# A change to a kernel

A Trainium2 kernel in raw Bass. Each change is traced through the code before it is run; then its result is given, and at the end why.

## The inputs

From the reference program:

~~~python
D_MODEL = 1024
BATCH = 1
SEQ = 256
DEPTH = 2
N_A = DEPTH // 2
N_B = DEPTH - N_A
POOL_WINDOWS = (2, 4, 8, 16)
POOL_GROUP = D_MODEL // len(POOL_WINDOWS)
N_HEADS = 16
HEAD_DIM = 64
N_KV_GROUPS = 4
HEADS_PER_GROUP = N_HEADS // N_KV_GROUPS
CMP_STRIDE = 16
CMP_LEN = 2 * CMP_STRIDE
CMP_HIDDEN = 128
SLC_BLOCK = 64
N_SELECT = 16
WINDOW = 512
Q_BLOCK = 64
N_BRANCH = 3
ROPE_THETA = 500000.0
ROT_DIM = HEAD_DIM // 4
D_FF = 2816
CONV_W = 3
PLE_DIM = 256
EPS = 1e-6
NEG = -1e30
FORCE_SCORE = 1e4
GRID_W = 64
CTX_LEN = 256
N_MOD = 6
SSD_HEADS = 16
SSD_HEAD_DIM = 64
SSD_INNER = SSD_HEADS * SSD_HEAD_DIM
SSD_GROUPS = 4
SSD_STATE = 128
SSD_CONV = 5
SSD_CHUNK = 128
SSD_BC = SSD_GROUPS * SSD_STATE
SSD_CONV_DIM = SSD_INNER + 2 * SSD_BC
SSD_STATE_COLS = SSD_CONV_DIM + 2 * SSD_HEADS
CF_CH = 1024
CF_KERNEL = 31
AB_IN = SSD_INNER + SSD_STATE_COLS + 2 * CF_CH
AB_OUT = SSD_INNER + CF_CH
HG_HEADS = 8
HG_DK = 128
HG_DV = D_MODEL // HG_HEADS
HG_KEY = HG_HEADS * HG_DK
def setup_inputs(seed=0):
    out = dict(first_inputs(seed))
    for name, value in second_inputs(seed + 1).items():
        if name != "x":
            out[name + "_2"] = value
    return out
def setup_inputs(seed=0):
    import zlib
    import numpy as np
    out = dict(_drawn_inputs(seed))
    spreads = {}
    factors = {'cmp_pos_k': 4.206,
     'cf_dw_b_2': 3.074,
     'cf_ln_b_2': 3.688,
     'hg_lb_2': 19.452,
     'norm_kv': 2.987,
     'ssd_conv_b_2': 3.086}
    for name, (base, spread) in spreads.items():
        noise = np.random.default_rng([zlib.crc32(name.encode()), seed]).standard_normal(out[name].shape)
        drawn = base * np.exp(spread * noise) if base else spread * noise
        out[name] = jnp.asarray(drawn.astype(out[name].dtype))
    for name, factor in factors.items():
        out[name] = (out[name] * factor).astype(out[name].dtype)
    return out
~~~

## The kernel

This version passes the check below. Parts that the changes do not touch are left out, as marked.

~~~python
from contextlib import ExitStack, contextmanager
import numpy as np
import concourse.bass as bass
from concourse import mybir
F32 = mybir.dt.float32
F32R = mybir.dt.float32r
BF16 = mybir.dt.bfloat16
I32 = mybir.dt.int32
U32 = mybir.dt.uint32
ALU = mybir.AluOpType
ACT = mybir.ActivationFunctionType
AX = mybir.AxisListType
P = 128
# ... lines 14 to 16 left out
T2 = 2 * T
EPS = 1e-6
NEG = -1e30
# ... lines 20 to 23 left out
HEADS, HD, GROUPS = 16, 64, 4
# ... lines 25 to 33 left out
def stage_semaphores(nc, stage, *names):
    sems = [nc.alloc_semaphore(f"{stage}_{n}") for n in names]
    yield sems
    nc.clear_and_free_semaphores(sems)
    nc.all_engine_barrier(sem_only=True)
# ... lines 39 to 44 left out
        self.ps = ctx.enter_context(nc.psum_tensor("ps", [P, 8, 512], F32))
# ... lines 46 to 55 left out
    def refill(self, sp, first, count, used, per=1, mult=1, base=0):
        count = max(0, min(count, self.n_slots - RING - first))
# ... lines 58 to 72 left out
        at = n % RING
# ... lines 74 to 78 left out
    squared, summed, rooted, _ = sems
# ... lines 80 to 84 left out
    squared, summed, _, _ = sems
    for t in range(KD):
        pe.wait_ge(squared, t + 1)
        mm = pe.matmul(k.ps[:, NORM_BANK, 0:n], k.ones[:, :], k.sq[:, t, 0:n], start=(t == 0), stop=(t == KD - 1))
    mm.then_inc(summed, 1)
def norm_vector(k, dve, sems, x, h, gain, n):
    _, _, rooted, normed = sems
# ... lines 92 to 99 left out
    k.ones = k.sb("ones", [P, P])
    k.ident = k.sb("ident", [P, P])
# ... lines 102 to 108 left out
        def _(sp):
            for to, of in loads:
                sp.dma_start(to, of).then_inc(loaded, 16)
            k.prefill(sp)
            sp.wait_ge(loaded, 16 * len(loads))
        @block.gpsimd
        def _(pool):
            pool.memset(k.ones[:, :], 1.0)
            pool.memset(k.eps[:, :], EPS)
            pool.memset(k.ident[:, :], 0.0).then_inc(cleared, 1)
            pool.wait_ge(cleared, 1)
            pool.affine_select(out=k.ident[:, :], in_=k.ident[:, :], compare_op=ALU.not_equal, fill=1.0,
                               base=0, pattern=[[-1, P]], channel_multiplier=1)
# ... lines 122 to 134 left out
            def _(sp):
                sp.dma_start(rcount[:, :, :], rcount_in).then_inc(loaded, 16)
                k.refill(sp, first, 2, mixed, mult=4)
            @block.scalar
            def _(act):
                norm_scalar(k, act, norm, x, T)
# ... lines 141 to 196 left out
        with stage_semaphores(nc, name, *NORM_SEMS, "rounded", "h_split", "used", "w_rounded", "w_split", "based", "conved", "gated",
                              "made", "hid_rounded", "hidden", "summed_down") as sems, \
# ... lines 199 to 202 left out
            def _(sp):
                k.refill(sp, first, 2 * (KF + DOWN_PAIRS), w_split, per=2)
            def matmul(pe, out, q, half, t, xt, start, stop):
                w = (w_hi[:, q % WB, half, t, :], w_lo[:, q % WB, half, t, :])
                return product_of_parts(pe, out, w, xt, start, stop)
# ... lines 208 to 314 left out
            def _(sp):
                sp.dma_start(pt[:, :, :], p_in).then_inc(loaded, 16)
                k.refill(sp, proj_slots, 2, projected, mult=4)
                k.refill(sp, gate_slots, KD, product)
# ... lines 319 to 348 left out
            def _(dve):
                norm_vector(k, dve, norm, x, k.h[:, :, 0:T], gain, T)
                for m in range(KD):
                    dve.wait_ge(gated, m + 1)
                    dve.wait_ge(kept, m + 1)
                    dve.tensor_tensor(proj[:, m, :], proj[:, m, :], gate[:, m % 2, :], ALU.mult).then_inc(applied, 1)
                    dve.drain()
                    dve.tensor_tensor(x[:, m, :], x[:, m, :], proj[:, m, :], ALU.add)
# ... lines 357 to 433 left out
                def _(sp):
                    for to, of in ((posf[:, :], pos), (small[:, :], cmp_small_in), (masks[:, :], masks_in),
                                   (gate_w[:, :, :], gate_w_in)):
                        sp.dma_start(to, of).then_inc(loaded, 16)
                    sp.wait_ge(norm[1], 1)
                    sp.dma_start(w1[:, :, :, :], cmp_w1_in).then_inc(w1_loaded, 16)
                    k.refill(sp, first, NK + NV + PAIRS, used)
                @block.gpsimd
                def _(pool):
                    pool.memset(vc[:, :, :], 0.0)
                    pool.memset(sc[:, :, :, :], 0.0)
                    pool.tensor_copy(ident_b[:, :], k.ident[:, :])
                    pool.wait_ge(loaded, 16 * LOADS)
                    pool.tensor_copy(mask_b[:, :], masks[:, 0:P])
                    pool.tensor_copy(cmask_b[:, :, :].rearrange("p q c -> p (q c)"), masks[:, P:P + 2 * NCMP])
                    pool.drain()
                    pool.sem_inc(cleared, 1)
# ... lines 451 to 807 left out
def linear_residual(k, name, first, inp, n, x, x_cols, modulated):
    nc = k.nc
    cond, bias, mods, weights, gains = modulated
    BANKS, MOD_BANK, TURN_BANK = 6, 6, 7
    with nc.sbuf_tensor(f"{name}_cond", [P, KD, MOD_CG], F32) as padded, nc.sbuf_tensor(f"{name}_rows", [P, MOD_RUN], F32) as rows, \
            stage_semaphores(nc, name, "product", "added", "mod_ready", "mod_used", "mod_taken", "mod_turned") as sems, \
            nc.Block(name=name, no_gpsimd_drain=True) as block:
        product, added, mod_ready, mod_used, mod_taken, mod_turned = sems
        PER = 1 + MOD_PER
        @block.sync
        def _(sp):
            for m in range(KD):
                for i in range(PER):
                    at = first + m * PER + i
                    if i < 2:
                        sp.wait_ge(mod_used if i else product, m + 1)
                    sp.dma_start(k.ring[:, at % RING], k.weights[at + RING]).then_inc(k.landed[at % RING], 16)
        @block.scalar
        def _(act):
            act.activation(padded[:, :, 0:2], cond, ACT.Silu).then_inc(mod_ready, 1)
            act.wait_ge(mod_used, KD)
            act.copy(rows[:, :], k.ps[:, MOD_BANK, :]).then_inc(mod_taken, 1)
# ... lines 830 to 846 left out
        def _(dve):
            dve.memset(padded[:, :, 2:], 0.0).then_inc(mod_ready, 1)
            for m in range(KD):
                dve.wait_ge(product, m + 1)
                dve.tensor_tensor(x[:, m, x_cols], k.ps[:, m % BANKS, 0:n], x[:, m, x_cols], ALU.add).then_inc(added, 1)
            dve.wait_ge(mod_turned, 1)
            mod_keep(k, dve, 0, TURN_BANK, bias, mods, weights, gains)
# ... lines 854 to 888 left out
    at = {}
    def put(name, arr):
        at[name] = (sum(c.shape[1] for c in cl), arr.shape[1])
# ... lines 892 to 911 left out
def first_block_shape_constants():
# ... lines 913 to 917 left out
    rope = np.zeros((P, 3 + P), np.float32)
# ... lines 919 to 938 left out
TT = T2 // P
SH, SP_, SG, SN = 16, 64, 4, 128
SREP = SH // SG
XBC = (SH * SP_ + 2 * SG * SN) // P
XS_TILES = SH * SP_ // P
SCONV, CFK = 5, 31
GRID = 64
ROWS = T // GRID
GH, GC = 8, 64
# ... lines 948 to 954 stand in the diff
def final_norm(k, x, gain, name):
    nc = k.nc
    with stage_semaphores(nc, name, *NORM_SEMS) as norm, nc.Block(name=name, no_gpsimd_drain=True) as block:
        @block.scalar
        def _(act):
            norm_scalar(k, act, norm, x, T)
        @block.tensor
        def _(pe):
            norm_tensor(k, pe, norm, T)
        @block.vector
        def _(dve):
            norm_vector(k, dve, norm, x, x, gain, T)
MOD_CG, MOD_RUN = 32, 512
# ... lines 968 to 974 left out
        at = j * MOD_RUN
        if at % D == 0:
            of = w(at // D)
        mm = pe.matmul(k.ps[j * MOD_CG:(j + 1) * MOD_CG, bank, :], padded[:, t, :], of[:, at % D:at % D + MOD_RUN],
                       start=(t == 0), stop=(t == KD - 1))
# ... lines 980 to 982 left out
        mm = pe.transpose(k.ps[:, bank, q * P:(q + 1) * P], rows[:, q * P:(q + 1) * P], k.ident[:, :])
# ... lines 984 to 988 left out
        of = k.ps[:, bank, q * P:(q + 1) * P].rearrange("p (j r) -> p j r", r=MOD_CG)[:, :, 0:2]
        b = bias[:, layer * N_MOD * KD:(layer + 1) * N_MOD * KD][:, tiles].unsqueeze(2).broadcast_to([P, P // MOD_CG, 2])
        last = dve.tensor_tensor(mods[:, layer, tiles, :], of, b, ALU.add)
    for which, scale in ((0, 1), (1, 4)):
# ... lines 993 to 1021 left out
    of = ap[:, t, j * T:(j + 1) * T]
    return of.rearrange("p (w r) -> p r w", r=ROWS) if by_column and j else of
def token_order(k, t, j, by_column):
    of = k.h[:, t, j * T:(j + 1) * T]
# ... lines 1026 to 1032 left out
def mod_norm_high(k, act, shift, made, h_hi, rounded, by_column=False):
    for t in range(KD):
        for j in range(SEGS):
            act.wait_ge(made, t * SEGS + j + 1)
            act.activation(segment(h_hi, t, j, by_column), token_order(k, t, j, by_column), ACT.Identity,
                           bias=shift[:, t, j:j + 1]).then_inc(rounded, 1)
def mod_norm_split(k, dve, norm, x, gain, shift, made, rounded, h_hi, h_lo, h_split, by_column=False):
# ... lines 1040 to 1042 left out
    for t in range(KD + 1):
        if t < KD:
            for j in range(SEGS):
                own = slice(j * T, (j + 1) * T)
# ... lines 1047 to 1054 left out
def cf_order():
    return [CFK // 2] + [j for j in range(CFK) if j != CFK // 2]
def tap_parts(of, to, j):
    s = j - CFK // 2
    lo, hi = max(0, -s), max(0, s)
    for rows in (1, ROWS):
        w = T // rows
        part = slice(0, T) if rows == 1 else slice(T, T2)
        yield (to[:, part].rearrange("p (r w) -> p r w", r=rows)[:, :, lo:w - hi],
               of[:, part].rearrange("p (r w) -> p r w", r=rows)[:, :, lo + s:w - hi + s])
def even_in(k, x, col, gain, shift, zs, xbc, dt, late_u, cond, padded, mod_bias, mods, weights, gains):
# ... lines 1066 to 1077 left out
    ftaps = col("cf_taps").rearrange("p (t j) -> p t j", j=CFK + 1)
    u, cf = k.sq, k.h
    keep = zs[:, KD - 2:, :]
    with ExitStack() as local:
# ... lines 1082 to 1088 left out
        scaled = (k.root, k.rstd)
        with stage_semaphores(nc, "even_in", *NORM_SEMS, "made", "rounded", "h_split", "used", "w_rounded", "w_split",
                              "gated", "freed", "based", "conved", "u_made", "dt_across", "dt_shifted", "dt_product",
                              "tap_scaled", "tap_added", "mod_used", "mod_taken", "mod_turned", "mod_kept", "mod_ready") as sems, \
                nc.Block(name="even_in", no_gpsimd_drain=True) as block:
            norm, (made, rounded, h_split, used, w_rounded, w_split, gated, freed, based, conved, u_made, dt_across, dt_shifted, dt_product,
                   tap_scaled, tap_added, mod_used, mod_taken, mod_turned, mod_kept, mod_ready) = sems[:4], sems[4:]
# ... lines 1096 to 1102 stand in the diff
            def whole(step, after):
                ends = first_mod + [MOD_LATE * KD]
                return [p for p in range(MOD_LATE) if 0 <= step - after < NM and ends[step - after] < (p + 1) * KD <= ends[step - after + 1]]
            @block.sync
# ... lines 1107 to 1249 left out
            def _(dve):
# ... lines 1251 to 1284 left out
                def step_logs():
                    dve.wait_ge(dt_product, 1)
                    bias = col("dt_bias").unsqueeze(1).broadcast_to([P, TT, 32])
# ... lines 1288 to 1313 left out
                for m in range(XBC):
# ... lines 1315 to 1330 left out
                    dve.sem_inc(freed, 1)
                    take_taps(share - share // 2)
def ssd(k, col, tri, dt, late_u, zs, xbc):
    nc = k.nc
    spare = k.sq[:, :, :].rearrange("p a b -> p (a b)")
    b_tok = spare[:, 0:TT * SG * SN].rearrange("p (t f) -> p t f", t=TT)
    states = spare[:, TT * SG * SN:].rearrange("p (d f) -> p d f", d=2)
    y = xbc[:, 0:XS_TILES, :]
    bf, cf_ = xbc[:, XS_TILES:XS_TILES + SG, :], xbc[:, XS_TILES + SG:, :]
    GW = SREP * SP_
    cf, ftaps = k.h, col("cf_taps").rearrange("p (t j) -> p t j", j=CFK + 1)
# ... lines 1342 to 1350 stand in the diff
            return act.activation(cf[:, m, :], of, ACT.Identity, scale=ftaps[:, m, j:j + 1], bias=ftaps[:, m, CFK:CFK + 1])
# ... lines 1352 to 1358 stand in the diff
        def sb(name, shape, dtype=F32):
            return local.enter_context(nc.sbuf_tensor(name, shape, dtype))
        xs_tok = sb("xs_tok", [P, TT, SH * SP_])
        la = sb("la", [P, TT, 2, SH])
        never = sb("never", [P, 2, P], BF16)
        ident_b = sb("ident_half", [P, P], BF16)
        acum = sb("acum", [P, TT, 2, SH])
        aneg = sb("aneg", [P, 2 * SH])
        nacum = sb("nacum", [P, TT, 2, SH])
        to_end = sb("to_end", [P, TT, 2, SH])
        cdec = sb("cdec", [P, TT, 2, SH])
        pick_head = sb("pick_head", [P, 2, SH], F32R)
# ... lines 1371 to 1508 stand in the diff
                        pe.matmul(k.ps[:, u % 2, h * P:(h + 1) * P], pick, ac_t[:, c, :], start=False, stop=True, skip_group_check=True)
                        if s:
                            pe.matmul(k.ps[:, 2 + u % 2, h * P:(h + 1) * P], pick, ac_t[:, c, :], start=True, stop=True)
                    if u >= 2:
                        pe.wait_ge(mixed, u - 1)
                    pe.matmul(k.ps[:, 4 + u % 2, 0:P], bf[:, g, c * P:(c + 1) * P], cf_[:, g, c * P:(c + 1) * P],
                              start=True, stop=True).then_inc(rows, 1)
                def back(u):
# ... lines 1517 to 1528 left out
                    if s:
                        pe.wait_ge(added, u - 2 * SG + 1)
                        for h in range(SREP):
                            hh = g * SREP + h
                            pe.matmul(places(h), states[:, d, hh * SP_:(hh + 1) * SP_], ce[:, u % 2, h, :],
                                      start=False, stop=True, skip_group_check=True)
# ... lines 1535 to 1562 stand in the diff
                        pool.wait_ge(summed, (i - 1) * SG)
                    pool.wait_ge(xdt_made, i + 1)
                    pool.tensor_tensor(heads(xw[:, i % 2, :]), heads(xdt[:, i % 2, :]),
                                       to_end[:, c, d, :].unsqueeze(2).broadcast_to([P, SH, SP_]), ALU.mult).then_inc(xw_made, 1)
                def fade(u):
                    s, d, c, g = units[u]
                    pool.wait_ge(summed, u + 1)
# ... lines 1570 to 1585 stand in the diff
                    s, d, c, _ = units[i * SG]
                    if i >= 2:
                        dve.wait_ge(summed, (i - 1) * SG)
                    dve.tensor_tensor(heads(xdt[:, i % 2, :]), heads(xs_tok[:, c, :]),
                                      dt4[:, c, d, :].unsqueeze(2).broadcast_to([P, SH, SP_]), ALU.mult).then_inc(xdt_made, 1)
                def front(u):
                    s, d, c, g = units[u]
                    dve.wait_ge(expd, u + 1)
                    if s:
                        dve.tensor_tensor(ce[:, u % 2], ce[:, u % 2], cf_[:, g, c * P:(c + 1) * P].unsqueeze(1).broadcast_to([P, SREP, P]),
                                          ALU.mult)
                    dve.tensor_tensor(seg[:, u % 2], seg[:, u % 2],
                                      k.ps[:, 4 + u % 2, 0:P].unsqueeze(1).broadcast_to([P, SREP, P]), ALU.mult).then_inc(mixed, 1)
# ... lines 1599 to 1606 stand in the diff
                    elif s < TT - 1:
                        dve.wait_ge(faded, u - 2 * SG + 1)
                        ad = dve.tensor_tensor(st, st, k.ps[:, 6 + u % 2, GW:2 * GW], ALU.add)
                    ad.then_inc(added, 1)
                def gate(u):
# ... lines 1612 to 1620 stand in the diff
                        back(u - 1)
                        if u - 1 >= NU - SG:
                            dve.drain()
# ... lines 1624 to 1647 left out
            def _(sp):
                sp.dma_start(late[0], late[1]).then_inc(late_landed, 16)
                k.refill(sp, first, NS, w_split, mult=2)
                sp.wait_ge(late_landed, 16)
# ... lines 1652 to 1785 left out
def moe(k, x, segs, gain, shift, gate, router_w, router_b, slot_number, tok_number, hbm, name):
# ... lines 1787 to 1791 left out
    with ExitStack() as local:
# ... lines 1793 to 1797 left out
        late = sb("late", [P, tt_n, EXPERTS])
# ... lines 1799 to 1801 left out
        with nc.sbuf_tensor(f"{name}_token_rows", [P, tt_n, D], F32) as rows:
# ... lines 1803 to 1821 left out
                              "turned", "kept", "rows_stored") as sems, nc.Block(name=f"{name}_route", no_gpsimd_drain=True) as block:
# ... lines 1823 to 1825 left out
            def _(sp):
                for tt in range(tt_n):
                    sp.wait_ge(kept, 2 * tt + 2)
                    sp.dma_start(rows_hbm[tt * P:(tt + 1) * P, :], rows[:, tt, :]).then_inc(rows_stored, 16)
                sp.wait_ge(rows_stored, 16 * tt_n)
# ... lines 1831 to 1856 left out
            def _(act):
                norm_scalar(k, act, norm, xin, n)
                mod_norm_shift(k, act, segs, shift, made, ready)
                act.wait_ge(routed, 1)
                act.activation(score[:, :, :, :].rearrange("p t g e -> p (t g e)"), k.ps[:, 6, 0:tt_n * EXPERTS], ACT.Sigmoid
                               ).then_inc(scored, 1)
                for u in range(UNITS):
                    act.wait_ge(turned, u + 1)
                    act.copy(rows[:, u // 2, u % 2 * 512:(u % 2 + 1) * 512], k.ps[:, u % BANKS, :]).then_inc(kept, 1)
# ... lines 1866 to 1939 left out
        tok = sb("tok", [P, tt_n, 2], F32R)
        idx = sb("idx", [P, 2], U32)
        got = sb("got", [P, 2, D])
        own = sb("own", [P, 2, KD, P], F32R)
# ... lines 1944 to 2208 left out
    with stage_semaphores(nc, f"{name}_combine", "scaled", "mixed", "turned", *[f"got{t}" for t in range(tt_n)]) as sems, \
            nc.Block(name=f"{name}_combine", no_gpsimd_drain=True) as block:
        (scaled, mixed, turned), got = sems[:3], sems[3:]
        @block.gpsimd
        def _(pool):
            for tt in range(tt_n):
                for c, to in enumerate((rows, other)):
                    pool.indirect_dma_start(out=to[:, tt, :], out_offset=None, in_=y_hbm,
                                            in_offset=bass.IndirectOffsetOnAxis(ap=pick[:, c, tt:tt + 1], axis=0)
                                            ).then_inc(got[tt], 16)
        @block.scalar
        def _(act):
            for tt in range(tt_n):
                act.wait_ge(got[tt], 32)
                act.mul(rows[:, tt, :], rows[:, tt, :], share[:, 0, tt:tt + 1]).then_inc(scaled, 1)
        @block.tensor
        def _(pe):
            for j in range(len(segs)):
                for tt in range(j * PER, (j + 1) * PER):
                    pe.wait_ge(mixed, tt + 1)
                    for m in range(KD):
                        at = m % 2 * T + tt % PER * P
                        mm = pe.transpose(k.ps[:, j * 4 + m // 2, at:at + P], rows[:, tt, m * P:(m + 1) * P], k.ident[:, :])
                mm.then_inc(turned, 1)
# ... lines 2233 to 2296 left out
            def _(act):
                with act.If(fullest > P):
                    with act.Fori(0, EXPERTS) as e:
                        for m in range(KE):
                            act.wait_ge(product, e * KE + m + 1)
                            act.wait_ge(hidden, e * KE + m + 1)
                            act.activation(act_g[:, m % 2, :], k.ps[:, m % 2, 0:n], ACT.Silu).then_inc(gated, 1)
# ... lines 2304 to 2326 left out
def odd_mixer(k, x, col, gain, shift, gate, hmask, reset):
# ... lines 2328 to 2330 left out
    with outer:
# ... lines 2332 to 2337 left out
        with ExitStack() as local:
# ... lines 2339 to 2362 left out
            PR, TURN, ATT, STATE, OUT = (0, 1, 2), 3, 4, (5, 6), 7
            with stage_semaphores(nc, "odd", *NORM_SEMS, "made", "rounded", "h_split", "used", "w_rounded", "w_split",
                                  "lb1", "lb2", "lb3", "v_made", "v_kept", "taken", "logged", "kx_made", "cum", "expd", "rels",
                                  "turned", "turn_kept", "atts", "att_kept", "states", "chained", "mixed", "kept") as sems, \
# ... lines 2367 to 2382 left out
                def _(sp):
                    k.refill(sp, in_slots, NS, w_split)
# ... lines 2385 to 2677 left out
            def _(sp):
                k.refill(sp, o_slots, 8, product)
            @block.scalar
            def _(act):
                for a in range(4):
                    act.activation(k.sq[:, a, :], oo[:, a, :], ACT.Square).then_inc(squared, 1)
                for a in range(4):
                    act.wait_ge(summed, a + 1)
                    act.activation(k.sq[:, 4 + a, :], k.ps[:, a, :], ACT.Sqrt, scale=1.0 / P, bias=k.eps[:, 0:1]).then_inc(rooted, 1)
# ... lines 2687 to 2721 left out
    late = KD
# ... lines 2723 to 2747 left out
        at[name] = (sum(c.shape[1] for c in cl), arr.shape[1])
# ... lines 2749 to 2772 left out
def second_block_shape_constants():
# ... lines 2774 to 2778 left out
    reset = (np.arange(T2) % GC != 0).astype(np.float32)
# ... lines 2780 to 2782 left out
def second_block(k, x, col, tri, hmask, reset, slot_number, tok_number, modulated, late, stop=None):
    hbm = (k.nc.dram_tensor("token_rows", [T2, D], F32).ap(), k.nc.dram_tensor("expert_rows", [EXPERTS * P, D], F32).ap())
    k.upto = tri[:, 0, :]
    cond, bias, mods, weights, gains = modulated
    def part(layer, i):
        return mods[:, layer, i * KD:(i + 1) * KD, :]
    router_w = col("router_w").rearrange("p (t e) -> p t e", t=KD)
    with ExitStack() as local:
        def sb(name, shape):
            return local.enter_context(k.nc.sbuf_tensor(name, shape, F32))
        zs = sb("zs", [P, KD, T2])
        cf = k.h
# ... lines 2795 to 2801 stand in the diff
    if stop == "mix0":
        return
    moe(k, x, (0, 1), gains[:, 0, 1], part(0, 3), part(0, 5), router_w, col("router_b"), slot_number, tok_number, hbm, "moe0")
# ... lines 2805 to 2810 left out
def build_program(nc, ins, out, n_slots, col_at):
    with ExitStack() as ctx:
        k = Kit(nc, ctx, ins["weights"], n_slots)
        stored = ctx.enter_context(nc.semaphore("stored"))
        both = k.sb("both", [P, KD, T2])
        small = k.sb("cols", [P, ins["cols"].shape[1]])
        masks = k.sb("masks", [P, 7 * P + T2 + 2 * TT])
        rope = k.sb("rope", [P, 3 + P])
        x = both[:, :, T:T2]
        tri = masks[:, 0:2 * P].rearrange("p (d l) -> p d l", d=2)
        hmask = masks[:, 2 * P:6 * P].rearrange("p (d l) -> p d l", d=4)
        reset = masks[:, 6 * P:6 * P + T2]
        slot_number = masks[:, 6 * P + T2:7 * P + T2]
        tok_number = masks[:, 7 * P + T2:]
        def col(name):
            at, n = col_at[name]
            return small[:, at:at + n]
# ... lines 2828 to 2834 stand in the diff
        mods = k.sb("mods", [P, 2, N_MOD * KD, 2])
        gains = k.sb("gains", [P, 2, 2, KD, 2])
        modulated = (col("cond").rearrange("p (t s) -> p t s", s=2), col("mod_b"), mods, (col("mix_g"), col("ffn_g")), gains)
        nsa(k, x, col("norm_kv"), col("norm_mix1"), ins["positions"], rope, ins["gate_w"],
            ins["cmp_w1"], ins["cmp_small"], ins["attn_masks"], modulated)
# ... lines 2840 to 2846 stand in the diff
            def _(sp):
                sp.dma_start(out, x).then_inc(stored, 16)
                sp.wait_ge(stored, 16)
def lay_out(a):
    first, parts, at = first_block_arrays(a)
# ... lines 2852 to 2863 left out
def kernel(**inputs):
    import concourse.bacc as bacc
    from concourse.bass_utils import run_bass_kernel_spmd
    arrays, at = lay_out({n: np.asarray(v) for n, v in inputs.items()})
    nc = bacc.Bacc("TRN2", target_bir_lowering=False, num_devices=1)
    ins = {n: nc.dram_tensor(f"in_{n}", v.shape, mybir.dt.from_np(v.dtype), kind="ExternalInput").ap()
# ... lines 2870 to 2875 left out
~~~

## The check

Each version is built for the chip and then run in the instruction-level simulator with its race detector on. The run must end, and the outputs must be finite and agree with the reference within bounds. A version can fail by a data race, a semaphore race, a deadlock, NaN or inf, wrong values, a read of memory that it has not written, or a refusal by the build. The simulator fills memory that was never written with NaN and refuses most reads of bytes that still belong to an earlier tile.

## Change 1, to the kernel above

~~~diff
--- before.py
+++ after.py
@@ -948,7 +948,7 @@
 NCH = T // GC
 EXPERTS, EGROUPS, EPG, TOPK = 16, 4, 4, 2
 DEXP = 512
-POOLED, PAIRED, ALONE, LATE_ALONE, LATE_POOLED = (2, 4, 5), (0, 1), (3,), 6, 7
+POOLED, PAIRED, ALONE, LATE = (2, 4, 5, 6), (0, 1), (3,), 7
 KE = DEXP // P
 def halves(ap):
     return ap.rearrange("p (s t) -> p s t", s=SEGS)
@@ -1096,7 +1096,7 @@
             BANKS = 4
             shared = [(m, j) for m in POOLED for j in cf_order()]
             def gated_input(m):
-                return late_u[:, m - LATE_ALONE, :] if m >= LATE_ALONE else u[:, m, :]
+                return late_u if m == LATE else u[:, m, :]
             FROM = 6
             def done(n):
                 return WB + 2 * n + 2
@@ -1342,9 +1342,9 @@
     dt_flat = dt[:, :, :].rearrange("p t c -> p (t c)")
     scaled = (k.root, k.rstd)
     pooled = cf_order()
-    EARLY = 16
+    EARLY = 6
     def scale_tap(act, i, added, count):
-        j, m, of = pooled[i], LATE_POOLED, late_u[:, LATE_POOLED - LATE_ALONE, :]
+        j, m, of = pooled[i], LATE, late_u
         if count >= 2:
             act.wait_ge(added, count - 1)
         if j == CFK // 2:
@@ -1352,7 +1352,7 @@
         return act.mul(scaled[i % 2][:, :], of, ftaps[:, m, j:j + 1])
     def add_tap(pool, i):
         if pooled[i] != CFK // 2:
-            for o, of in tap_parts(scaled[i % 2], cf[:, LATE_POOLED], pooled[i]):
+            for o, of in tap_parts(scaled[i % 2], cf[:, LATE], pooled[i]):
                 pool.tensor_tensor(o, of, o, ALU.add)
         pool.drain()
     with ExitStack() as local:
@@ -1371,138 +1371,43 @@
         ac_t = sb("ac_t", [P, TT, P], F32R)
         dt4 = dt[:, :, :].rearrange("p t (d h) -> p t d h", d=2)
         la_flat = la[:, :, :, :].rearrange("p t d h -> p (t d h)")
-        with stage_semaphores(nc, "ssd_prep", "a_ready", "la_ready", "cleared", "turned", "kept", "summed", "across", "rounded",
-                              "ended", "dt_abs", "dt_log", "late_scaled", "late_added") as sems, nc.Block(name="ssd_prep", no_gpsimd_drain=True) as block:
-            a_ready, la_ready, cleared, turned, kept, summed, across, rounded, ended, dt_abs, dt_log, late_scaled, late_added = sems
-            ROWS_D = 32
-            @block.tensor
-            def _(pe):
-                def turn_tokens(n):
-                    tt, b = divmod(n, 3)
-                    if n >= 5:
-                        pe.wait_ge(kept, n - 4)
-                    for j in range(4):
-                        mm = pe.transpose(k.ps[:, n % 5, j * P:(j + 1) * P], xbc[:, b * 4 + j, tt * P:(tt + 1) * P], k.ident[:, :])
-                    mm.then_inc(turned, 1)
-                for n in range(3):
-                    turn_tokens(n)
-                pe.wait_ge(la_ready, 1)
-                for c in range(TT):
-                    for d in range(2):
-                        at = (c * 2 + d) * SH
-                        pe.matmul(k.ps[:, 6, at:at + SH], tri[:, d, :], la[:, c, d, :], start=True, stop=True)
-                        mm = pe.matmul(k.ps[:, 7, at:at + SH], k.ones[:, :], la[:, c, d, :], start=True, stop=True)
-                mm.then_inc(summed, 1)
-                for c in range(TT):
-                    for d in range(2):
-                        mm = pe.matmul(k.ps[d * ROWS_D:d * ROWS_D + SH, 5, c * P:(c + 1) * P], la[:, c, d, :], tri[:, d, :],
-                                       start=True, stop=True)
-                mm.then_inc(across, 1)
-                for n in range(3, TT * 3):
-                    turn_tokens(n)
-            @block.gpsimd
-            def _(pool):
-                pool.memset(ac_t[:, :, :].bitcast(F32), 0.0)
-                pool.tensor_copy(ident_b[:, :], k.ident[:, :])
-                pool.drain()
-                pool.sem_inc(cleared, 1)
-                for i in range(EARLY):
-                    pool.wait_ge(late_scaled, i + 1)
-                    add_tap(pool, i)
-                    pool.sem_inc(late_added, 1)
-            @block.scalar
-            def _(act):
-                act.activation(aneg[:, :], col("a_log"), ACT.Exp).then_inc(a_ready, 1)
-                act.wait_ge(dt_abs, 1)
-                act.activation(la_flat, la_flat, ACT.Exp, scale=-1.0)
-                act.drain()
-                act.activation(la_flat, la_flat, ACT.Ln, bias=k.ones[:, 0:1]).then_inc(dt_log, 1)
-                def early_tap(i):
-                    scale_tap(act, i, late_added, i).then_inc(late_scaled, 1)
-                def keep_tokens(n):
-                    act.wait_ge(turned, n + 1)
-                    tt, b = divmod(n, 3)
-                    to = xs_tok[:, tt, b * 512:(b + 1) * 512] if b < 2 else b_tok[:, tt, :]
-                    act.activation(to, k.ps[:, n % 5, :], ACT.Copy).then_inc(kept, 1)
-                for n in range(3):
-                    keep_tokens(n)
-                    early_tap(n)
-                act.wait_ge(across, 1)
-                act.wait_ge(cleared, 1)
-                for d in range(2):
-                    own = slice(d * ROWS_D, d * ROWS_D + SH)
-                    act.copy(ac_t[own, :, :].rearrange("p c l -> p (c l)"), k.ps[own, 5, :]).then_inc(rounded, 1)
-                for n in range(3, TT * 3):
-                    keep_tokens(n)
-                    early_tap(n)
-                act.wait_ge(ended, 1)
-                for a in (to_end, cdec):
-                    act.activation(a[:, :, :, :], a[:, :, :, :], ACT.Exp)
-                for i in range(TT * 3, EARLY):
-                    early_tap(i)
-                for m in range(XS_TILES):
-                    act.mul(y[:, m, :], y[:, m, :], col("ssd_d")[:, m:m + 1])
-            @block.vector
-            def _(dve):
-                def late_taps(count):
-                    m, of = LATE_ALONE, late_u[:, 0, :]
-                    for j in alone[:count]:
-                        if j == CFK // 2:
-                            dve.tensor_scalar(cf[:, m, :], of, ftaps[:, m, j:j + 1], ftaps[:, m, CFK:CFK + 1], ALU.mult, ALU.add)
-                        else:
-                            for o, i in tap_parts(of, cf[:, m], j):
-                                dve.scalar_tensor_tensor(o, i, ftaps[:, m, j:j + 1], o, ALU.mult, ALU.add)
-                        dve.drain()
-                    del alone[:count]
-                dve.scalar_tensor_tensor(la_flat, dt_flat, -1.0, dt_flat, ALU.mult, ALU.max).then_inc(dt_abs, 1)
-                alone = cf_order()
-                late_taps(2)
-                dve.wait_ge(a_ready, 1)
-                dve.tensor_scalar(aneg[:, :], aneg[:, :], -1.0, None, ALU.mult)
-                dve.wait_ge(dt_log, 1)
-                dve.scalar_tensor_tensor(dt_flat, dt_flat, 0.0, la_flat, ALU.max, ALU.add)
-                dve.drain()
-                dve.tensor_tensor(la[:, :, :, :].rearrange("p t d h -> p t (d h)"), dt[:, :, :],
-                                  aneg[:, :].unsqueeze(1).broadcast_to([P, TT, 2 * SH]), ALU.mult).then_inc(la_ready, 1)
-                halves_of = [k.ident[:, i * 2 * ROWS_D:(i + 1) * 2 * ROWS_D].rearrange("p (d r) -> p d r", d=2)[:, :, 0:SH]
-                             for i in range(2)]
-                dve.tensor_tensor(pick_head[:, :, :], halves_of[0], halves_of[1], ALU.add)
-                dve.tensor_scalar(never[:, :, :], tri[:, :, :], 1.0, -NEG, ALU.subtract, ALU.mult)
-                late_taps(4)
-                dve.wait_ge(summed, 1)
-                flat = [a[:, :, :, :].rearrange("p t d h -> p (t d h)") for a in (acum, to_end, nacum, cdec)]
-                dve.tensor_copy(flat[0], k.ps[:, 6, 0:TT * 2 * SH])
-                dve.tensor_copy(flat[3], k.ps[:, 7, 0:TT * 2 * SH])
-                dve.drain()
-                dve.tensor_scalar(flat[2], flat[0], -1.0, None, ALU.mult)
-                dve.tensor_tensor(flat[1], flat[3], flat[0], ALU.subtract).then_inc(ended, 1)
-                late_taps(2)
-                dve.wait_ge(rounded, 2)
-                for d in range(2):
-                    own = slice(d * ROWS_D, d * ROWS_D + SH)
-                    low = slice(2 * ROWS_D + d * ROWS_D, 2 * ROWS_D + d * ROWS_D + SH)
-                    dve.tensor_tensor(ac_t[low, :, :].rearrange("p c l -> p (c l)"), k.ps[own, 5, :],
-                                      ac_t[own, :, :].rearrange("p c l -> p (c l)"), ALU.subtract)
-                late_taps(len(alone))
         xdt = sb("xdt", [P, 2, SH * SP_])
         xw = sb("xw", [P, 2, SH * SP_])
         seg = sb("seg", [P, 2, SREP, P])
         ce = sb("ce", [P, 2, SREP, P])
         units = [(s, d, (s if d == 0 else s ^ 1), g) for s in range(TT) for d in range(2) for g in range(SG)]
         NU = len(units)
-        with stage_semaphores(nc, "ssd", "rows", "expd", "mixed", "summed", "added", "xdt_made", "xw_made", "faded", "late_scaled", "late_added") as sems, \
-                nc.Block(name="ssd_scan", no_gpsimd_drain=True) as block:
-            rows, expd, mixed, summed, added, xdt_made, xw_made, faded, late_scaled, late_added = sems
+        ROWS_D = 32
+        GROUPS, FIRST = TT * 3, TT // 2 * 3
+        def group_bank(n):
+            return n % 5 if n < FIRST else 2 + n % 2
+        with stage_semaphores(nc, "ssd", "a_ready", "la_ready", "cleared", "turned", "kept", "sums", "across", "rounded", "ended",
+                              "rows_made", "decayed", "dt_abs", "dt_log", "late_scaled", "late_added", "rows", "expd", "mixed",
+                              "summed", "added", "xdt_made", "xw_made", "faded") as sems, \
+                nc.Block(name="ssd", no_gpsimd_drain=True) as block:
+            (a_ready, la_ready, cleared, turned, kept, sums, across, rounded, ended, rows_made, decayed, dt_abs, dt_log, late_scaled,
+             late_added, rows, expd, mixed, summed, added, xdt_made, xw_made, faded) = sems
             def heads(ap):
                 return ap.rearrange("p (h e) -> p h e", e=SP_)
             @block.tensor
             def _(pe):
+                def turn_tokens(n):
+                    tt, b = divmod(n, 3)
+                    if n >= FIRST:
+                        pe.wait_ge(kept, max(n - 1, 5))
+                    elif n >= 5:
+                        pe.wait_ge(kept, n - 4)
+                    for j in range(4):
+                        mm = pe.transpose(k.ps[:, group_bank(n), j * P:(j + 1) * P], xbc[:, b * 4 + j, tt * P:(tt + 1) * P], k.ident[:, :])
+                    mm.then_inc(turned, 1)
                 def front(u):
                     s, d, c, g = units[u]
                     if u >= 2:
                         pe.wait_ge(expd, u - 1)
                     pe.matmul(k.ps[:, u % 2, :].rearrange("p (h l) -> p h l", h=SREP), ident_b[:, :],
                               never[:, d, :].unsqueeze(1).broadcast_to([P, SREP, P]), start=True, stop=False, skip_group_check=True)
+                    if u == 2 * SG:
+                        pe.wait_ge(kept, GROUPS)
                     for h in range(SREP):
                         hh = g * SREP + h
                         pick = pick_head[:, d, hh:hh + 1].broadcast_to([P, P])
@@ -1535,28 +1440,41 @@
                     pe.wait_ge(xw_made, u // SG + 1)
                     pe.matmul(k.ps[:, 6 + u % 2, GW:2 * GW], b_tok[:, c, g * SN:(g + 1) * SN], xw[:, v, g * GW:(g + 1) * GW],
                               start=True, stop=True).then_inc(summed, 1)
+                for n in range(4):
+                    turn_tokens(n)
+                pe.wait_ge(la_ready, 1)
+                for c in range(TT):
+                    for d in range(2):
+                        mm = pe.matmul(k.ps[d * ROWS_D:d * ROWS_D + SH, 5, c * P:(c + 1) * P], la[:, c, d, :], tri[:, d, :],
+                                       start=True, stop=True)
+                mm.then_inc(across, 1)
+                for c in range(TT):
+                    for d in range(2):
+                        at = (c * 2 + d) * SH
+                        pe.matmul(k.ps[:, 6, at:at + SH], tri[:, d, :], la[:, c, d, :], start=True, stop=True)
+                        mm = pe.matmul(k.ps[:, 7, at:at + SH], k.ones[:, :], la[:, c, d, :], start=True, stop=True)
+                mm.then_inc(sums, 1)
+                for n in range(4, FIRST):
+                    turn_tokens(n)
+                pe.wait_ge(cleared, 1)
+                pe.wait_ge(rows_made, 1)
+                pe.wait_ge(kept, FIRST)
                 front(0)
                 front(1)
+                pe.wait_ge(ended, 1)
                 for u in range(NU):
                     back(u)
                     if u + 2 < NU:
                         front(u + 2)
-            @block.scalar
-            def _(act):
-                for u, (s, d, c, g) in enumerate(units):
-                    act.wait_ge(rows, u + 1)
-                    if u >= 2:
-                        act.wait_ge(summed, u - 1)
-                    for h in range(SREP):
-                        ex = act.activation(seg[:, u % 2, h, :], k.ps[:, u % 2, h * P:(h + 1) * P], ACT.Exp,
-                                            bias=nacum[:, c, d, g * SREP + h:g * SREP + h + 1])
-                    if s:
-                        ex = act.activation(ce[:, u % 2].rearrange("p h l -> p (h l)"), k.ps[:, 2 + u % 2, :], ACT.Exp)
-                    ex.then_inc(expd, 1)
-                    if EARLY + u < CFK:
-                        scale_tap(act, EARLY + u, late_added, u).then_inc(late_scaled, 1)
+                    if FIRST + u < GROUPS:
+                        turn_tokens(FIRST + u)
             @block.gpsimd
             def _(pool):
+                def take_tap(i):
+                    if i < CFK:
+                        pool.wait_ge(late_scaled, i + 1)
+                        add_tap(pool, i)
+                        pool.sem_inc(late_added, 1)
                 def weigh(i):
                     s, d, c, _ = units[i * SG]
                     if i >= 2:
@@ -1570,16 +1488,63 @@
                     st = heads(states[:, d, g * GW:(g + 1) * GW])
                     pool.tensor_tensor(st, st, cdec[:, c, d, g * SREP:(g + 1) * SREP].unsqueeze(2).broadcast_to([P, SREP, SP_]),
                                        ALU.mult).then_inc(faded, 1)
+                pool.memset(ac_t[:, :, :].bitcast(F32), 0.0)
+                pool.tensor_copy(ident_b[:, :], k.ident[:, :])
+                pool.drain()
+                pool.sem_inc(cleared, 1)
+                for i in range(EARLY):
+                    take_tap(i)
+                pool.wait_ge(decayed, 1)
                 weigh(0)
                 for u in range(NU):
                     if u % SG == 0 and u // SG + 1 < NU // SG:
                         weigh(u // SG + 1)
-                    if EARLY + u < CFK:
-                        pool.wait_ge(late_scaled, u + 1)
-                        add_tap(pool, EARLY + u)
-                        pool.sem_inc(late_added, 1)
+                    take_tap(EARLY + u)
                     if 2 * SG <= u < NU - 2 * SG:
                         fade(u)
+            @block.scalar
+            def _(act):
+                def keep_tokens(n):
+                    act.wait_ge(turned, n + 1)
+                    tt, b = divmod(n, 3)
+                    to = xs_tok[:, tt, b * 512:(b + 1) * 512] if b < 2 else b_tok[:, tt, :]
+                    act.activation(to, k.ps[:, group_bank(n), :], ACT.Copy).then_inc(kept, 1)
+                def late_tap(i):
+                    if i < CFK:
+                        scale_tap(act, i, late_added, i).then_inc(late_scaled, 1)
+                act.activation(aneg[:, :], col("a_log"), ACT.Exp).then_inc(a_ready, 1)
+                act.wait_ge(dt_abs, 1)
+                act.activation(la_flat, la_flat, ACT.Exp, scale=-1.0)
+                act.drain()
+                act.activation(la_flat, la_flat, ACT.Ln, bias=k.ones[:, 0:1]).then_inc(dt_log, 1)
+                for n in range(4):
+                    keep_tokens(n)
+                    late_tap(n)
+                act.wait_ge(across, 1)
+                act.wait_ge(cleared, 1)
+                for d in range(2):
+                    own = slice(d * ROWS_D, d * ROWS_D + SH)
+                    act.copy(ac_t[own, :, :].rearrange("p c l -> p (c l)"), k.ps[own, 5, :]).then_inc(rounded, 1)
+                for n in range(4, FIRST):
+                    keep_tokens(n)
+                act.wait_ge(ended, 1)
+                act.activation(to_end[:, :, :, :], to_end[:, :, :, :], ACT.Exp)
+                act.activation(cdec[:, :, :, :], cdec[:, :, :, :], ACT.Exp).then_inc(decayed, 1)
+                for i in range(4, EARLY):
+                    late_tap(i)
+                for u, (s, d, c, g) in enumerate(units):
+                    act.wait_ge(rows, u + 1)
+                    if u >= 2:
+                        act.wait_ge(summed, u - 1)
+                    for h in range(SREP):
+                        ex = act.activation(seg[:, u % 2, h, :], k.ps[:, u % 2, h * P:(h + 1) * P], ACT.Exp,
+                                            bias=nacum[:, c, d, g * SREP + h:g * SREP + h + 1])
+                    if s:
+                        ex = act.activation(ce[:, u % 2].rearrange("p h l -> p (h l)"), k.ps[:, 2 + u % 2, :], ACT.Exp)
+                    ex.then_inc(expd, 1)
+                    if FIRST + u < GROUPS:
+                        keep_tokens(FIRST + u)
+                    late_tap(EARLY + u)
             @block.vector
             def _(dve):
                 def spread(i):
@@ -1599,8 +1564,15 @@
                 def back(u):
                     s, d, c, g = units[u]
                     dve.wait_ge(summed, u + 1)
-                    yy = y[:, 2 * g:2 * g + 2, c * P:(c + 1) * P]
-                    ad = dve.tensor_tensor(yy, yy, k.ps[:, 6 + u % 2, 0:GW].rearrange("p (a l) -> p a l", a=2), ALU.add)
+                    tok = slice(c * P, (c + 1) * P)
+                    if s % 2 == 0:
+                        for i in range(2):
+                            m = 2 * g + i
+                            ad = dve.scalar_tensor_tensor(y[:, m, tok], y[:, m, tok], skip[:, m:m + 1],
+                                                          k.ps[:, 6 + u % 2, i * P:(i + 1) * P], ALU.mult, ALU.add)
+                    else:
+                        yy = y[:, 2 * g:2 * g + 2, tok]
+                        ad = dve.tensor_tensor(yy, yy, k.ps[:, 6 + u % 2, 0:GW].rearrange("p (a l) -> p a l", a=2), ALU.add)
                     st = states[:, d, g * GW:(g + 1) * GW]
                     if s == 0:
                         ad = dve.tensor_copy(st, k.ps[:, 6 + u % 2, GW:2 * GW])
@@ -1612,9 +1584,38 @@
                     g = units[u][3]
                     for m in (2 * g, 2 * g + 1):
                         dve.tensor_tensor(zs[:, m, :], y[:, m, :], zs[:, m, :], ALU.mult)
+                skip = col("ssd_d")
+                dve.scalar_tensor_tensor(la_flat, dt_flat, -1.0, dt_flat, ALU.mult, ALU.max).then_inc(dt_abs, 1)
+                dve.wait_ge(a_ready, 1)
+                dve.tensor_scalar(aneg[:, :], aneg[:, :], -1.0, None, ALU.mult)
+                dve.wait_ge(dt_log, 1)
+                dve.scalar_tensor_tensor(dt_flat, dt_flat, 0.0, la_flat, ALU.max, ALU.add)
+                dve.drain()
+                dve.tensor_tensor(la[:, :, :, :].rearrange("p t d h -> p t (d h)"), dt[:, :, :],
+                                  aneg[:, :].unsqueeze(1).broadcast_to([P, TT, 2 * SH]), ALU.mult).then_inc(la_ready, 1)
+                halves_of = [k.ident[:, i * 2 * ROWS_D:(i + 1) * 2 * ROWS_D].rearrange("p (d r) -> p d r", d=2)[:, :, 0:SH]
+                             for i in range(2)]
+                dve.tensor_tensor(pick_head[:, :, :], halves_of[0], halves_of[1], ALU.add)
+                dve.tensor_scalar(never[:, :, :], tri[:, :, :], 1.0, -NEG, ALU.subtract, ALU.mult)
+                dve.wait_ge(rounded, 2)
+                for d in range(2):
+                    own = slice(d * ROWS_D, d * ROWS_D + SH)
+                    low = slice(2 * ROWS_D + d * ROWS_D, 2 * ROWS_D + d * ROWS_D + SH)
+                    lw = dve.tensor_tensor(ac_t[low, :, :].rearrange("p c l -> p (c l)"), k.ps[own, 5, :],
+                                           ac_t[own, :, :].rearrange("p c l -> p (c l)"), ALU.subtract)
+                lw.then_inc(rows_made, 1)
+                dve.wait_ge(sums, 1)
+                flat = [a[:, :, :, :].rearrange("p t d h -> p (t d h)") for a in (acum, to_end, nacum, cdec)]
+                dve.tensor_copy(flat[0], k.ps[:, 6, 0:TT * 2 * SH])
+                dve.tensor_copy(flat[3], k.ps[:, 7, 0:TT * 2 * SH])
+                dve.drain()
+                dve.tensor_scalar(flat[2], flat[0], -1.0, None, ALU.mult)
+                dve.tensor_tensor(flat[1], flat[3], flat[0], ALU.subtract).then_inc(ended, 1)
+                dve.wait_ge(kept, 3)
                 spread(0)
                 for u in range(NU):
                     if u % SG == 0 and u // SG + 1 < NU // SG:
+                        dve.wait_ge(kept, GROUPS if u else FIRST)
                         spread(u // SG + 1)
                     front(u)
                     if u:
@@ -2795,7 +2796,7 @@
         dt = sb("dt", [P, TT, 2 * SH])
         with k.nc.sbuf_tensor("xbc", [P, XBC, T2], F32) as xbc:
             padded = xbc[:, XBC - 2, 0:KD * MOD_CG].rearrange("p (t r) -> p t r", t=KD)
-            late_u = late[0].rearrange("p (m t) -> p m t", m=2)
+            late_u = late[0]
             even_in(k, x, col, gains[:, 0, 0], part(0, 0), zs, xbc, dt, late_u, cond, padded, bias, mods, weights, gains)
             ssd(k, col, tri, dt, late_u, zs, xbc)
         even_out(k, x, col, zs, cf, part(0, 2), late)
@@ -2828,7 +2829,7 @@
         def taps(i):
             return col(f"taps{i}").rearrange("p (t f) -> p t f", f=4)
         constants(k, [(x, ins["x"]), (both[:, :, 0:T], ins["context"]), (small[:, :], ins["cols"]),
-                      (masks[:, 0:2 * P], ins["masks"][:, 0:2 * P]), (masks[:, 6 * P + T2:], ins["masks"][:, 6 * P + T2:]), (rope[:, :], ins["rope"])])
+                      (masks[:, 0:2 * P], ins["masks"][:, 0:2 * P]), (masks[:, 6 * P:], ins["masks"][:, 6 * P:]), (rope[:, :], ins["rope"])])
         pool_mixer(k, x, col("norm_mix0"), col("pool_scale"), ins["rcount"])
         conv_ffn(k, x, col("norm_ffn0"), taps(0), "ffn0")
         ple(k, x, col("norm_ple0"), ins["ple_in"][0], "ple0")
@@ -2840,7 +2841,7 @@
         conv_ffn(k, x, col("norm_ffn1"), taps(1), "ffn1")
         ple(k, x, col("norm_ple1"), ins["ple_in"][1], "ple1")
         final_norm(k, x, col("norm_final"), "norm_first")
-        second_block(k, both, col, tri, hmask, reset, slot_number, tok_number, modulated, (masks[:, 2 * P:6 * P + T2], ins["masks"][:, 2 * P:6 * P + T2]))
+        second_block(k, both, col, tri, hmask, reset, slot_number, tok_number, modulated, (masks[:, 2 * P:6 * P], ins["masks"][:, 2 * P:6 * P]))
         final_norm(k, x, col("final_g"), "norm_second")
         with nc.Block(name="store") as block:
             @block.sync
~~~

### Trace

1. Hunks in order.
- Constants: `POOLED` becomes (2, 4, 5, 6) and `LATE` = 7 replaces the two late names.
- `gated_input`: tile 7 is `late_u`, the others come from `u`.
- `EARLY` goes from 16 to 6. `scale_tap` and `add_tap` use `LATE` and a flat `late_u`.
- The `ssd_prep` block is removed. Its work moves into one block "ssd" with 23 semaphores, `group_bank`, and constants `ROWS_D`, `GROUPS`, `FIRST`.
- PE: four turns, `across` (bank 5), `sums` (banks 6, 7), two more turns, fronts, then the unit loop with `turn_tokens(FIRST + u)`.
- Pool: clears, six taps, wait on `decayed`, loop.
- ACT: token copies, exponentials, unit loop with `keep_tokens(FIRST + u)`.
- DVE: preparation moved in, `skip` folded into `back`, and new waits on `kept` before each `spread`.
- `second_block`: `late_u = late[0]`. The masks load now starts at column 6P, and the late region is 2P:6P.

2. Sizes. `ac_t` is [P, TT, P], and one half of its rows is copied from a whole 512-column bank, so TT = 4 and T2 = 512. SG = 4, so NU = 4·2·4 = 32. GROUPS = 12 and FIRST = 6. Units 0–7 have s = 0, units 8–15 have s = 1, and units 16–31 use chunks 2 and 3.

3. Masks and late region. 6P − 2P = 512 columns, exactly one T2 tile, so a flat `late_u` has the right width. `reset` occupies 6P to 6P+T2. Is it still loaded? Yes, by `(masks[:, 6 * P:], ins["masks"][:, 6 * P:])`. Tile 6 is now taken through `shared` in `even_in`. The distribution of those taps is partly left out, so nothing is concluded from it.

4. Early banks. Groups 0–5 use banks 0, 1, 2, 3, 4, 0. Group 5 waits `kept` >= 1, which frees bank 0. `across` writes bank 5, and no turn uses it. ACT reads bank 5 after `across`. DVE reads it after `rounded` >= 2, when both ACT reads are complete. Sums go to banks 6 and 7, and DVE waits `sums`. Before `front(0)`, PE waits `cleared`, `rows_made` and `kept` >= 6, so banks 0–5 are drained. Before `back(0)` it waits `ended`, which covers banks 6 and 7 because the incrementing subtract follows the copies and a drain. No bank conflict appears here.

5. Operands prepared earlier. `pick_head` and `never` are written by DVE before `lw`, whose increment is `rows_made`. `nacum` is written before the `ended` instruction, and ACT waits `ended` before its unit loop. `cdec` and `to_end` are exponentiated before `decayed`, which Pool waits on. The low rows of `ac_t` are written by DVE from bank 5 and SBUF, one PSUM input only, which is legal by the Trainium skill's PSUM page. The new `scalar_tensor_tensor` in `back` likewise has one PSUM tensor input.

6. Do the taps stall ACT and Pool at the start? ACT taps 0–3 wait `late_added` up to 2. Pool needs only its clears and then `late_scaled` 1 to 4. ACT increments `decayed` before tap 4, while Pool waits taps 4 and 5 before `decayed`. Tap 5 waits `late_added` >= 4. The chain ends with no cycle.

7. Late groups, banks. n = 6..11 take banks 2, 3, 2, 3, 2, 3. Group 8 waits `kept` >= 7, so group 6 has left bank 2. Group 11 waits `kept` >= 10, so group 9 has left bank 3. Fronts first use banks 2 and 3 at unit 8, behind `pe.wait_ge(kept, GROUPS)`. Memory is protected, but progress remains to be checked.

8. First trips. PE: `back(0)`, `front(2)`, turn 6; `back(1)`, `front(3)`, turn 7; `back(2)`, `front(4)`, turn 8; `back(3)`, `front(5)`, turn 9. DVE at u = 0 waits `kept` >= FIRST = 6, which was reached in the preparation, then runs `spread(1)` and `front(0)`. Trips 1–3 have no `kept` wait. DVE reaches `mixed` = 4 after `front(3)`. PE's `front(5)` waits `mixed` >= 4, which is satisfied, so turn 9 is issued and `turned` = 10.

9. Middle trip, DVE at u = 4. The condition `u % SG == 0 and u // SG + 1 < NU // SG` reads 0 == 0 and 2 < 8, so `dve.wait_ge(kept, GROUPS if u else FIRST)` waits for 12. This stands before `front(4)`, the only instruction that can take `mixed` from 4 to 5.

10. Who raises `kept` to 12? ACT's `keep_tokens(11)`, which waits `turned` >= 12, and before it `keep_tokens(10)`, which waits `turned` >= 11. The value `turned` = 11 comes from `turn_tokens(10)`, issued by PE at the end of trip u = 4. That trip first runs `back(4)` and `front(6)`. The printed front holds `if u >= 2: pe.wait_ge(mixed, u - 1)`, so `front(6)` waits `mixed` >= 5. The wait inside `back` is left out and is not needed for this argument.

11. Is there another route? All increments of `turned` are in `turn_tokens`, all increments of `kept` in `keep_tokens`, and all increments of `mixed` in DVE's `front`. Groups 10 and 11 are issued only from loop trips 4 and 5. PE's stream holds turn 10 behind `front(6)`, and DVE's holds `front(4)` behind the `kept` wait. The cycle is: DVE waits `kept` 12, ACT waits `turned` 11, PE waits `mixed` 5, and DVE has not issued `front(4)`. `kept` stops at 10 at most. No timing changes this.

12. The remaining places. `skip` applies only to even s: s = 0 covers chunks 0 and 1, and s = 2 covers chunks 2 and 3, each once and before any accumulation. Overwriting `y` for tokens 0–255 does not touch the tokens that groups 6–11 still read. The `spread(0)` wait `kept` >= 3 covers both `xs_tok` halves of chunk 0.

13. Weighing. The bank reuse, the one-tile late region and the folded skip close on printed waits. The DVE wait for all 12 groups at unit 4 is certain to be unsatisfiable on every schedule, since two of those groups are issued only after PE passes a wait on that unit's `mixed`. No race or bad read was found before it. The forecast is a deadlock among the vector, tensor and scalar engines in the merged block.

Verdict before the run: it deadlocks (chance of passing: 3 in 100).

### Result

The version deadlocked.

~~~text
DeadlockException: Deadlock detected!
simulate(): machine quiescent with 45 timeline(s) still parked — deadlock:
  core 0 I-11578: parked on SemWait { wait: SyncWait { sync_type: semaphore, id: 130, ant_name: Some("ssd_mixed"), wait_mode: sem_ge_imm, wait_value: Some(5), wait_reg: None }, receive_overhead_ns: 29 }
  core 0 I-12296: parked on SemWait { wait: SyncWait { sync_type: semaphore, id: 133, ant_name: Some("ssd_xdt_made"), wait_mode: sem_ge_imm, wait_value: Some(3), wait_reg: None }, receive_overhead_ns: 35 }
[cut]
~~~

## Trying a fix

Steps 9 to 11 found it: `ssd_mixed` 5 is PE's `front(6)`, and `ssd_xdt_made` 3 is Pool's `weigh(2)`, starved by the same DVE stop. The cut hides the rest. Chunk 2 is first spread by `spread(4)`, at u = 12, and chunk 3 by `spread(5)`, at u = 16, so before u = 12 no spread needs a count above 6.

~~~diff
--- before.py
+++ after.py
@@ -1616,5 +1616,5 @@
                 for u in range(NU):
                     if u % SG == 0 and u // SG + 1 < NU // SG:
-                        dve.wait_ge(kept, GROUPS if u else FIRST)
+                        dve.wait_ge(kept, GROUPS if u >= 3 * SG else FIRST)
                         spread(u // SG + 1)
                     front(u)
~~~

At u = 4 and 8 DVE now needs only `kept` 6, and `spread(2)` and `spread(3)` read chunks 1 and 0, covered by groups 0 to 5. PE issues group 11 in trip 5, so 12 is reachable by u = 12, before `spread(4)` and before `back(16)` overwrites `y`. The printed bank and tap waits close. The remaining risk is a fault in the later trips, or wrong values from the left-out tap distribution, that the deadlock hid. Chance of passing: 87 in 100.

The patched version passed the check.

The run confirms that 6 suffices before `spread(2)` and `spread(3)`, and 12 before `spread(4)`; it was not run on a chip. The patch cures the fault and gives up no overlap or part of the change. No run tested the other hunks alone. The cause says "`ssd_mixed` 5 is PE's `front(6)`", a guess: the parked wait is likely in `back(4)`, whose left-out lines come earlier in that trip. No other printed place needs mending.

## Why change 1 failed

The deciding rule is in the code: a wait must not stand ahead of the work that its increments depend on. Before the change, `ssd_prep` turned and kept all 12 groups, with no wait on `mixed`, and ended before the `ssd_scan` block began. The Trainium skill's page "Debugging Trainium Hangs" lists unsatisfiable semaphore waits as a cause of hangs, so a chip would hang too (not run).

The trace in hindsight. Steps 9 to 11 decided it, and they hold. Recounted: 32 units, 12 groups, six turned early, four more on trips 0 to 3, hence `kept` at most 10. Step 10 set aside the left-out wait in `back`; `front(6)` closes the cycle by its printed line, though the parked instruction may be in `back(4)`. Step 3 left the left-out distribution of taps open. TT = 4 was inferred from shapes, and the run of the patched version agrees with it. That run also supports the bank reuse and the folded skip that steps 4, 7 and 12 closed, in the simulator only and not each alone.

To carry over. When preparation work is moved into a pipelined loop, find for each wait on its counter the loop trip that issues the last needed increment, and check that nothing on the way to that increment waits on work standing behind that wait. A count above what the next read needs is harmless while it can still be reached; where it cannot, ask for the smaller count that the read needs.
